# A change to a kernel

A Trainium2 kernel in raw Bass. Each change is traced through the code before it is run; then its result is given, and at the end why.

## The inputs

From the reference program:

~~~python
D_MODEL = 1024
BATCH = 1
SEQ = 256
DEPTH = 2
CHUNK = 64
N_MIXERS = 2
POOL_WINDOWS = (2, 4, 8, 16)
POOL_GROUPS = len(POOL_WINDOWS)
POOL_GW = D_MODEL // POOL_GROUPS
N_HEADS = 16
HEAD_DIM = D_MODEL // N_HEADS
LEFT_CHUNKS = 8
BAND_CHUNKS = LEFT_CHUNKS + 1
BAND = BAND_CHUNKS * CHUNK
REL_CLIP = 256
D_FF = 2816
CONV_W = 3
N_A = (DEPTH + 1) // 2
N_B = DEPTH // 2
EPS = 1e-6
DEPTH_2 = 1
RET_HEADS = 8
RET_DK = 64
RET_DV = 128
RET_CHUNK = 128
ROPE_BASE = 10000.0
SB_HEADS = 8
SB_DH = 64
SB_BLOCK = 128
PEER_HEADS = 8
N_KEYS = 128
N_EXPERTS = N_KEYS * N_KEYS
PEER_TOPK = 16
PEER_DKEY = 256
PEER_CHUNK = 128
RET_QK = RET_HEADS * RET_DK
RET_V = RET_HEADS * RET_DV
SB_W = SB_HEADS * SB_DH
IN_SIZES = (RET_QK, RET_QK, RET_V, RET_V, SB_W, SB_W, SB_W, D_MODEL, D_MODEL)
IN_WIDTH = sum(IN_SIZES)
_drawn_inputs = setup_inputs
def setup_inputs(seed=0):
    out = dict(first_inputs(seed))
    for name, value in second_inputs(seed + 1).items():
        if name != "x":
            out[name + "_2"] = value
    return out
def setup_inputs(seed=0):
    import zlib
    import numpy as np
    out = dict(_drawn_inputs(seed))
    spreads = {}
    factors = {'attn_q_norm': 8.0,
     'attn_k_norm': 8.0,
     'attn_rel_bias': 3.495,
     'ffn_conv_b': 3.16,
     'norm_attn_2': 3.824,
     'ret_q_norm_2': 7.126,
     'ret_k_norm_2': 7.228,
     'ret_group_norm_2': 20.917,
     'sb_q_norm_2': 32.76,
     'sb_k_norm_2': 30.467,
     'norm_ffn_2': 28.128}
    for name, (base, spread) in spreads.items():
        noise = np.random.default_rng([zlib.crc32(name.encode()), seed]).standard_normal(out[name].shape)
        drawn = base * np.exp(spread * noise) if base else spread * noise
        out[name] = __import__('jax').numpy.asarray(drawn.astype(out[name].dtype))
    for name, factor in factors.items():
        out[name] = (out[name] * factor).astype(out[name].dtype)
    return out
~~~

## The kernel

This version passes the check below. Parts that the changes do not touch are left out, as marked.

~~~python
import math
from contextlib import ExitStack
import numpy as np
import concourse.bass as bass
from concourse import mybir
F = mybir.dt.float32
R = mybir.dt.float32r
U32 = mybir.dt.uint32
B16 = mybir.dt.bfloat16
ALU = mybir.AluOpType
ACT = mybir.ActivationFunctionType
AX = mybir.AxisListType.X
T = 256
D = 1024
KD = D // 128
FF = 2816
JF = FF // 128
# ... lines 18 to 80 left out
ATT, MIX, PQ, UP, WP = AT["qk", 8], AT["sqk", 0], AT["pq", 0], AT["u", 0], AT["w", 0]
# ... lines 82 to 86 left out
NSP = 64
ND = T - NSP
DENSE = slice(NSP, T)
PAIRED = slice(NSP, 128)
# ... lines 91 to 137 left out
TAKEN += [("v", j) for j in range(EARLY_SUMS, NSP)]
N_EARLY = NSP + EARLY_SUMS
TAKE_SLOT = {ROUTED + 93 * e // (N_EARLY - 1): TAKEN[e] for e in range(N_EARLY)}
DOT_SLOT = {c: j for c, (kind, j) in TAKE_SLOT.items() if kind == "u"}
SUM_SLOT = {2 + 5 * (j - EARLY_SUMS) // 2: j for j in range(EARLY_SUMS, NSP)}
# ... lines 143 to 153 left out
def c128(i):
    return slice(128 * i, 128 * i + 128)
def head_rows(a):
    return slice(64 * a, 64 * a + 64)
# ... lines 158 to 164 left out
def build(nc, wall, par, con, xt, rel, keys, utab, out):
    ctx = ExitStack()
    with ctx:
        def sb(name, shape, dt=F, where=None):
            return (where or ctx).enter_context(nc.sbuf_tensor(name, shape, dt))
        def sem(name):
            return ctx.enter_context(nc.semaphore(name))
        XT = sb("XT", [128, KD, T])
        RAW = sb("RAW", [128, NRAW, BLK])
        WH, WL = sb("WH", [128, NSPLIT, BLK], R), sb("WL", [128, NSPLIT, BLK], R)
        PAR, COM = sb("PAR", [128, NPAR]), sb("COM", [128, NCOMMON])
# ... lines 176 to 178 left out
        bank = [ctx.enter_context(nc.psum_tensor(f"ps{i}", [128, 512], F)) for i in range(8)]
        IDENT, ONE = COM[:, 0:128], COM[:, 128:129]
# ... lines 181 to 183 left out
        def acc(m, first=0):
            return bank[first + m // 2][:, (m % 2) * T:(m % 2) * T + T]
# ... lines 186 to 190 left out
        HH, HL = sb("HH", [128, KD, T], R, early), sb("HL", [128, KD, T], R, early)
        SQN = sb("SQN", [128, KD, T], F, early)
# ... lines 193 to 204 left out
        with ExitStack() as ph:
            B = sb("B", [128, 16, 384], F, ph)
            Q, K = sb("Q", [128, KD, T], F, ph), sb("K", [128, KD, T], F, ph)
# ... lines 208 to 210 left out
            AH, AL = sb("AH", [128, KD, T], R, ph), sb("AL", [128, KD, T], R, ph)
        with ExitStack() as ph:
            MASK, TRI, ONES = (sb(n, [128, 128], F, ph) for n in ("MASK", "TRI", "ONES"))
# ... lines 214 to 219 left out
            RG, GA, GB = (sb(n, [128, KD, T], F, ph) for n in ("RG", "GA", "GB"))
# ... lines 221 to 230 left out
            RTH, RTL = sb("RTH", [128, KD, T], R, ph), sb("RTL", [128, KD, T], R, ph)
        early.close()
        with ExitStack() as ph:
# ... lines 234 to 236 left out
            RB = sb("RB", [128, 4, T], B16, ph)
            RB3 = sb("RB3", [128, T], F, ph)
            IREP = sb("IREP", [128, 128, 2], B16, ph)
            OH2 = sb("OH2", [128, 2, 512], B16, ph)
            OHS = sb("OHS", [128, 4096], B16, ph)
            GT_ = sb("GT_", [128, 2, T], F, ph)
            GG = sb("GG", [128, NGG, 448], R, ph)
            UB, VB = sb("UB", [128, NGET, D], F, ph), sb("VB", [128, NGET, D], F, ph)
            XS, YS = sb("XS", [128, D], F, ph), sb("YS", [128, D], F, ph)
            IDXU, IDXV = sb("IDXU", [128, NSP], U32, ph), sb("IDXV", [128, NSP], U32, ph)
# ... lines 247 to 252 stand in the diff
        ONEH = OHS[:, :].rearrange("p (s a w i t) -> p s a w i t", s=2, a=4, w=2, t=2)
        OH2 = OH2[:, :, :].rearrange("p s (w i t) -> p s w i t", w=2, t=2)
        top = 128 * ND
        def scratch(m, n):
# ... lines 257 to 269 left out
        SMALL = scratch(1, 1440)[:, 0, :].bitcast(B16)
# ... lines 271 to 285 left out
        s_x, s_hh, s_hl, s_sq, s_sum, s_n1, s_ms, s_pw, s_iv, s_bc, s_rn, s_acc = (sem(n) for n in (
            "s_x", "s_hh", "s_hl", "s_sq", "s_sum", "s_n1", "s_ms", "s_pw", "s_iv", "s_bc", "s_rn", "s_acc"))
        s_const, s_bs, s_xb, s_pn, s_pm = (sem(n) for n in ("s_const", "s_bs", "s_xb", "s_pn", "s_pm"))
        s_v0, s_a1, s_v1, s_cv, s_silu, s_srn, s_v3, s_gh, s_gl = (sem(n) for n in (
            "s_v0", "s_a1", "s_v1", "s_cv", "s_silu", "s_srn", "s_v3", "s_gh", "s_gl"))
# ... lines 291 to 297 left out
        s_z, s_zc, s_zb, s_zx, s_zl, s_zn, s_zs, s_zt, s_za, s_ze, s_zv, s_sbh, s_sbl = (sem(n) for n in (
            "s_z", "s_zc", "s_zb", "s_zx", "s_zl", "s_zn", "s_zs", "s_zt", "s_za", "s_ze", "s_zv", "s_sbh", "s_sbl"))
# ... lines 300 to 302 left out
        s_xin, s_xn, s_qt, s_scm, s_sc, s_route, s_gt, s_rtr = (sem(n) for n in (
            "s_xin", "s_xn", "s_qt", "s_scm", "s_sc", "s_route", "s_gt", "s_rtr"))
        s_cand = sem("s_cand")
        d_u, d_v = ([sem(f"{n}{i}") for i in range(NGET)] for n in ("d_u", "d_v"))
        s_zero, s_xe, s_xsp, s_xs, s_idx, s_dot, s_act, s_wgt, s_vs, s_half, s_ys, s_mlow = (sem(n) for n in (
            "s_zero", "s_xe", "s_xsp", "s_xs", "s_idx", "s_dot", "s_act", "s_wgt", "s_vs", "s_half", "s_ys",
# ... lines 309 to 340 left out
        def sync_program(sp):
            sp.dma_start(PAR[:, :], par).then_inc(d_par, 16)
            for k in range(4):
                two = slice(2 * k, 2 * k + 2)
                sp.dma_start(XT[:, two, :], xt[:, two, :]).then_inc(d_x[k], 16)
            sp.dma_start(COM[:, :], con[:, 0:NCOMMON]).then_inc(d_con, 16)
            for b in range(N_BLOCKS):
                if b in SPARE:
                    continue
                if b in (WP - 1, WP + 2):
                    first = WP + (b > WP)
                    sp.wait_ge(s_bt, NQUAD - 1 + SPARE[first])
                    sp.dma_start(raw(first), wall[first]).then_inc(d_first[SPARE[first]], 16)
# ... lines 354 to 364 left out
                if b == MIX + 5:
                    sp.wait_ge(s_x, 32)
                    for name, t in (("mask", MASK), ("tri", TRI), ("ones", ONES)):
# ... lines 368 to 382 left out
            sp.dma_start(out[0, 0:NSP, :], YS[0:NSP, :]).then_inc(d_out, 16)
# ... lines 384 to 386 left out
            sp.dma_start(out[0, PAIRED, :].rearrange("t (k c) -> t k c", k=2), XO[0:NSP, 0:2, :]).then_inc(d_out, 16)
# ... lines 388 to 390 left out
        def pool_program(pool):
# ... lines 392 to 415 left out
            def ffn(l):
                for j in range(JF):
                    q = JF * l + j
# ... lines 419 to 468 left out
            pool.memset(ZERO[:, :], 0.0).then_inc(s_zero, 1)
            pool.wait_ge(s_zero, 1)
            pool.memset(YS[NSP:128, :], 0.0).then_inc(s_zero, 1)
            pool.wait_ge(s_zero, 2)
# ... lines 473 to 482 left out
        def scalar_program(act):
            def high(b):
                wait_raw(act, b)
                wait_place(act, b)
                act.activation(halves(b)[0], raw(b), ACT.Copy).then_inc(s_hi, 1)
            def enter(r):
                b0 = ENTRY[r]
                def square(m):
                    act.activation(SQN[:, m, :], XT[:, m, :], ACT.Square).then_inc(s_sq, 1)
                if r:
                    act.wait_ge(s_n1, r)
                for m in range(KD):
# ... lines 495 to 500 left out
                    act.activation(HH[:, m, :], XT[:, m, :], ACT.Identity, scale=par_col(GAIN[r], m)).then_inc(s_hh, 1)
# ... lines 502 to 524 left out
            for m in range(KD):
                act.activation(XT[:, m, :], XT[:, m, :], ACT.Identity, bias=BS[:, m:m + 1]).then_inc(s_xb, 1)
# ... lines 527 to 535 left out
            def ffn(l):
                def conv_now(j):
                    act.wait_ge(s_v0, JF * l + j + 1)
                    act.activation(FC[:, j % 2, :], FG[:, j % 2, :], ACT.Identity, bias=par_col(f"conv_b{l}", j),
                                   scale=par_col(f"conv{l}", 44 + j)).then_inc(s_a1, 1)
                def silu(j):
                    act.wait_ge(s_cv, JF * l + j + 1)
                    act.activation(FS[:, j % 2, :], FC[:, j % 2, :], ACT.Silu).then_inc(s_silu, 1)
                def product_high(j):
                    if j >= 3:
                        act.wait_ge(s_blk, AT[f"out{l}", j - 3] + 1)
                    act.wait_ge(s_v3, JF * l + j + 1)
                    act.activation(FH[:, j % 3, :], FP[:, j % 2, :], ACT.Copy).then_inc(s_gh, 1)
# ... lines 549 to 578 left out
            def group_copied(g):
                for t_ in range(2):
                    if g == 3:
                        act.wait_ge(s_nt, 4)
                    act.activation(NAT[:, 1, t_, :], bank[NAT_BANK[g][t_]][:, :], ACT.Copy).then_inc(s_nq, 1)
            def group_taken(g, dst, gain):
                for i in range(2):
                    act.wait_ge(s_nt, 2 * g + i + 1)
                    o, src = dst[:, 2 * i:2 * i + 2, :].rearrange("p k t -> p (k t)"), bank[NTR_BANK[g][i]][:, :]
                    if gain is None:
                        act.activation(o, src, ACT.Copy).then_inc(s_nev, 1)
                    else:
                        act.activation(o, src, ACT.Copy, scale=par_col(gain)).then_inc(s_nev, 1)
# ... lines 592 to 598 left out
            def weights_copied(m):
                for a in range(2):
                    act.wait_ge(s_ptr, 2 * m + a + 1)
                    act.activation(PT[:, 2 * m + a, :], bank[PTR_BANK[a]][:, 0:384], ACT.Copy).then_inc(s_pt, 1)
            def values_high(g):
                act.wait_ge(s_at, g + 1)
                act.activation(AH[:, 2 * g:2 * g + 2, :].rearrange("p k t -> p (k t)"), bank[PV_BANK[g]][:, :],
                               ACT.Copy).then_inc(s_ah, 1)
# ... lines 607 to 632 left out
            def stick_copied(m):
                if m >= 2:
                    act.wait_ge(s_zv, m - 1)
                for a in range(2):
                    act.wait_ge(s_z, 2 * m + a + 1)
                    act.activation(ZS[:, m % 2, 384 * a:384 * a + 384], bank[Z_BANK[m][a]][:, 0:384], ACT.Copy,
# ... lines 639 to 652 left out
            def stick_high(m):
                act.wait_ge(s_zv, m + 1)
                act.activation(SBH[:, m, :], bank[Z_BANK[m][0]][:, 0:T], ACT.Copy).then_inc(s_sbh, 1)
            def retention_taken(m):
# ... lines 657 to 661 left out
                act.activation(LS[:, m % 2, 0:512], bank[2][:, :], ACT.Copy).then_inc(s_uc, 1)
            def retention_high(m):
                for a in range(2):
                    h = 2 * m + a
                    act.wait_ge(s_ug, h + 1)
                    act.activation(RTH[:, h, :], LS[:, m % 2, T * a:T * a + T], ACT.Copy).then_inc(s_rth, 1)
            for n in range(3, 71):
# ... lines 669 to 709 left out
                if n in RBR_SLOT:
# ... lines 711 to 714 left out
                    act.activation(MH[:, m % 3, :], RP[:, m % 2, :], ACT.Copy).then_inc(s_gh, 1)
            enter(5)
            def query(k):
                act.wait_ge(s_blk, PQ + k + 1)
                src = bank[6 if k == 2 else 4 + k if k < 2 else 4 + (k + 1) % 2]
                act.activation(QT[:, k, :], src[:, 0:T], ACT.Copy).then_inc(s_qt, 1)
# ... lines 721 to 742 left out
            def met(i, n):
                act.wait_ge(s_mm, i + 1)
                src = bank[7 - i % 2][:, :].rearrange("p (t c) -> p c t", t=4)
                act.activation(BIG3[:, n:128, 4 * i:4 * i + 4], src[:, n:128, :], ACT.Copy).then_inc(s_mc, 1)
            def weighted(i):
# ... lines 748 to 750 left out
                for t in range(4):
                    j = NSP + 4 * i + t
                    ins = act.activation(ONEH[:, i % 2, 3, t // 2, :, t % 2], OH2[:, i % 2, t // 2, :, t % 2], ACT.Copy,
                                         scale=RB3[:, j:j + 1])
                ins.then_inc(s_pp, 1)
            def residual_taken():
                act.wait_ge(s_xin, 1)
                for k in range(2):
                    act.activation(YS[0:NSP, 512 * k:512 * k + 512], bank[7][64 * k:64 * k + 64, :], ACT.Copy).then_inc(s_xe, 1)
            def sparse_x_taken():
                act.wait_ge(s_xsp, 1)
                for k in range(2):
                    act.activation(XS[:, 512 * k:512 * k + 512], bank[7 - k][:, :], ACT.Copy).then_inc(s_xs, 1)
            for k in range(2):
                query(k)
            for l in range(3, 16):
                query(l - 1)
                if l == 4:
                    residual_taken()
                if l == 7:
                    sparse_x_taken()
# ... lines 772 to 776 left out
            def activations_high(c):
                if c >= NGG:
                    act.wait_ge(s_blk, WP + c - NGG + 1)
                act.activation(GG[:, c % NGG, 0:64], BIG3[:, c, 0:64], ACT.Copy)
                act.activation(GG[:, c % NGG, 256:448], BIG3[:, c, :], ACT.Copy).then_inc(s_gh, 1)
# ... lines 782 to 785 left out
            for c in range(128):
                if c:
# ... lines 788 to 801 left out
                    if j % GROUP == GROUP - 1 and j < NSP - 1:
# ... lines 803 to 806 left out
            activated(NSP // GROUP - 1)
            act.wait_ge(s_tmg, tmg_of(127) + 1)
            activations_high(2)
            for c in range(127):
# ... lines 811 to 814 left out
                if c == 122:
                    act.wait_ge(s_vs, NSP)
                    act.activation(XS[0:NSP, :], YS[NSP:128, :], ACT.Copy).then_inc(s_half, 1)
            for k in range(2):
                act.wait_ge(s_acc, 12 + k + 1)
                act.activation(UB[0:NSP, 0, 512 * k:512 * k + 512], bank[k][64:128, :], ACT.Copy).then_inc(s_mlow, 1)
            act.wait_ge(s_acc, 15)
            act.activation(XO[:, 2, :], bank[2][:, :], ACT.Copy).then_inc(s_mlow, 1)
            act.wait_ge(s_blk, N_BLOCKS)
            act.activation(XO[:, 3, :], bank[3][:, :], ACT.Copy).then_inc(s_mlow, 1)
        def tensor_program(pe):
            def mm(o, l, r, start, stop):
                return pe.matmul(o, l, r, start=start, stop=stop, skip_group_check=True)
# ... lines 828 to 831 left out
            def project(b, o, hi, lo, nk=KD, base=0, per_k=None, done_k=None):
                wh, wl = halves(b)
                for k in range(nk):
                    if per_k is not None:
                        pe.wait_ge(s_hl, per_k + k + 1)
                    c = slice(base + 128 * k, base + 128 * k + 128)
# ... lines 838 to 841 left out
            def block(b, o, hi=HH, lo=HL, per_k=None, done_k=None):
                wait_low(pe, b)
                project(b, o, hi, lo, KD, 0, per_k, done_k).then_inc(s_blk, 1)
            def direct(b, o):
                wait_raw(pe, b)
                for k in range(KD):
                    ins = mm(o, raw(b)[:, c128(k)], XT[:, k, DENSE], k == 0, k == KD - 1)
                ins.then_inc(s_blk, 1)
            def accumulate(b, hi, lo, first=False, free=None, at=0):
                wait_low(pe, b)
                wh, wl = halves(b)
                for m in range(KD):
                    if free is not None and m % 2 == 0:
# ... lines 855 to 864 stand in the diff
                        pe.wait_ge(*made[1])
                    for m in range(m0, m0 + n):
                        ins = mm3(acc(m, first), wh[:, c128(m)], wl[:, c128(m)], *ops[i], False, i == 1)
                    if m == 7:
                        ins.then_inc(s_blk, 1)
                    elif i:
                        ins.then_inc(s_acc, 1)
            def natural(b, kb, two, per_k=None):
                wait_low(pe, b)
                wh, wl = halves(b)
                for k2 in range(2):
                    if per_k is not None:
                        pe.wait_ge(s_hl, per_k + 2 * kb + k2 + 1)
                    for t_ in range(2):
                        k, c = 2 * kb + k2, slice(512 * k2, 512 * k2 + 512)
                        ins = mm3(bank[two[t_]][:, :], HH[:, k, c128(t_)], HL[:, k, c128(t_)], wh[:, c], wl[:, c],
                                  k == 0, k == KD - 1)
                ins.then_inc(s_blk, 1)
            def norm_sum(r, o):
                pe.wait_ge(s_sum, 4 * r + 4)
                mm(o[:, 0:1], SQN[:, 0, c128(0)], ONE, True, True)
                mm(o[:, 1:2], SQN[:, 0, c128(1)], ONE, True, True).then_inc(s_n1, 1)
            def norm_spread(r, o):
                pe.wait_ge(s_iv, 4 * r + 4)
                mm(o[:, c128(0)], SM[0][:, 0:1].to_broadcast([128, 128]), IDENT, True, True)
                mm(o[:, c128(1)], SM[0][:, 1:2].to_broadcast([128, 128]), IDENT, True, True).then_inc(s_bc, 1)
            def enter(r):
# ... lines 892 to 894 left out
                for k in range(KD + 2):
                    if k < KD:
                        pe.wait_ge(s_hl, 8 * r + k + 1)
                    if k == 2:
                        wait_low(pe, b0 + 1)
                    for b, o, i in ((b0, bank[4], k), (b0 + 1, bank[5], k - 2)):
                        if 0 <= i < KD:
                            wh, wl = halves(b)
# ... lines 903 to 911 stand in the diff
                wait_low(pe, half)
                pe.wait_ge(s_hl, 8)
                for t_ in range(2):
                    for g2 in range(2):
                        g, o = 2 * half + g2, 256 * g2
                        for k in range(2):
                            c = slice(512 * g2 + 256 * k, 512 * g2 + 256 * k + 256)
                            ins = mm3(bank[t_ + 2 * half][:, o:o + 256], HH[:, 2 * g + k, c128(t_)],
                                      HL[:, 2 * g + k, c128(t_)], WH[:, half, c], WL[:, half, c],
# ... lines 921 to 923 left out
            for m in range(KD):
# ... lines 925 to 927 left out
                mm(o[:, 0:T], ZN[:, 0, c128(m)], WIN[:, g, 0:T], True, False)
                mm(o[:, 128:T], ZN[:, 1, c128(m)], WIN[:, g, T:384], False, True).then_inc(s_pm, 1)
            enter(1)
            def ffn(l):
                base = JF * l
                def out_block(j):
                    pe.wait_ge(s_gl, base + j + 1)
                    accumulate(AT[f"out{l}", j], FH[:, j % 3, :], FL[:, j % 3, :], j == 0)
                for j in range(1, JF):
                    if j >= 2:
                        pe.wait_ge(s_v3, base + j - 1)
                    block(AT[f"val{l}", j], bank[5 + 2 * (j % 2)][:, 0:T])
                    if j < JF - 1:
                        pe.wait_ge(s_v0, base + j)
                        block(AT[f"gate{l}", j + 1], bank[4 + 2 * ((j + 1) % 2)][:, 0:T])
                    if j < JF - 2:
# ... lines 944 to 950 stand in the diff
                    pe.wait_ge(s_rr, 4 * (g - 6) + 4)
                    pe.wait_ge(s_nsq, 2 * g + 2)
                elif g in SCALED:
                    pe.wait_ge(s_nsc, 2 * SCALED[g] + 2)
# ... lines 955 to 965 left out
                for i in range(2):
                    for j in range(4):
                        ins = pe.transpose(bank[NTR_BANK[g][i]][:, c128(j)], nat[:, g % 2, j % 2, c128(2 * i + j // 2)], IDENT)
# ... lines 969 to 977 left out
            def turn(m):
# ... lines 979 to 981 left out
                for a in range(2):
                    for i in range(3):
                        ins = pe.transpose(bank[PTR_BANK[a]][:, c128(i)], SS[:, 2 * m + a, c128(i)], IDENT)
# ... lines 985 to 998 left out
            def values_turned(g):
                pe.wait_ge(s_an, g + 1)
                for i in range(4):
                    ins = pe.transpose(bank[PV_BANK[g]][:, c128(i)], NSQ[:, 0, g % 2, c128(i)], IDENT)
# ... lines 1003 to 1008 left out
            for n in range(31):
# ... lines 1010 to 1028 left out
                else:
                    accumulate_last(b, [(AH[:, m, :], AL[:, m, :]) for m in (6, 7)], [(s_al, 4), (s_al, 4)], 4)
# ... lines 1031 to 1046 left out
            def stick_scores(m):
                pe.wait_ge(s_nev, 12)
                if m == 0:
                    pe.wait_ge(s_rn, 3)
                    pe.wait_ge(d_mid, 96)
                if m >= 2:
                    pe.wait_ge(s_sbl, m - 1)
                for a in range(2):
                    o, r = bank[Z_BANK[m][a]], head_rows(a)
                    mm(o[:, 0:T], SK[r, m, 0:128], SQ[r, m, :], True, False)
                    mm(o[:, T:384], SK[r, m, 128:T], SQ[r, m, 128:T], False, False)
# ... lines 1058 to 1065 stand in the diff
                    o, n2 = bank[Z_BANK[m][a]], NS[:, m % 2, 384 * a:384 * a + 384]
                    mm(o[:, 0:T], TRI[:, :], n2[:, 0:T], True, False)
                    mm(o[:, 128:T], ONES[:, :], n2[:, T:384], False, False)
                    mm(o[:, T:384], TRI[:, :], n2[:, T:384], False, True).then_inc(s_zt, 1)
            def stick_values(m):
# ... lines 1071 to 1088 left out
            def retention_values(m):
# ... lines 1090 to 1093 left out
                for a in range(2):
                    h, o, st = 2 * m + a, T * a, ZS[:, m % 2, 384 * a:384 * a + 384]
                    mm(bank[2][:, o:o + T], RV[:, 0, c128(h)], st[:, 0:T], True, False)
                    ins = mm(bank[2][:, o + 128:o + T], RV[:, 1, c128(h)], st[:, T:384], False, True)
# ... lines 1098 to 1108 left out
            def retention_turn(m):
                pe.wait_ge(s_hinv, 4 * m + 4)
                for k in range(2):
                    ins = pe.transpose(bank[7][0:2, T + 128 * k:T + 128 * k + 128], MS[m % 2][0][:, k, :], IDENT)
                ins.then_inc(s_htr, 1)
            def retention_spread(m):
# ... lines 1115 to 1119 left out
                for a in range(2):
                    mm(bank[3][:, T * a:T * a + T], SELR[0:2, c128(a)], MTH[0:2, :], a == 0, False)
                    ins = mm(bank[3][:, T * a:T * a + T], SELR[0:2, c128(a)], MTL[0:2, :], False, a == 1)
                ins.then_inc(s_hsel, 1)
            for n in range(71):
# ... lines 1125 to 1163 left out
                elif n < 70:
                    m = 5 if n == 69 else (n - 58) // 2
                    pe.wait_ge(s_gl, 2 * JF + m + 1)
                    accumulate(b, MH[:, m % 3, :], ML[:, m % 3, :], m == 0)
                else:
                    accumulate_last(b, [(MH[:, m % 3, :], ML[:, m % 3, :]) for m in (6, 7)],
                                    [(s_gl, 2 * JF + 7), (s_gl, 2 * JF + 8)])
# ... lines 1171 to 1185 left out
                for m in range(4):
# ... lines 1187 to 1191 left out
                    elif u == 3:
                        retention_sums(m)
                    elif u == 6:
                        retention_turn(m)
# ... lines 1196 to 1221 stand in the diff
                pe.wait_ge(s_qt, 4 * q4 + 4)
                for t_ in range(2):
                    if q4 == 1:
                        pe.wait_ge(s_xs, 1 + t_)
                    elif q4:
                        pe.wait_ge(s_sc, 2 * q4 - 1 + t_)
                    elif t_ == 0:
                        pe.wait_ge(s_xe, 2)
                    for l in range(4 * q4, 4 * q4 + 4):
                        ins = mm(bank[7 - t_][:, c128(l % 4)], QT[:, l, c128(t_)], KEY[:, l % 2, :], True, True)
                    ins.then_inc(s_scm, 1)
            def route_turn(t_):
                pe.wait_ge(s_gt, 3 * t_ + 3)
                pe.wait_ge(s_sc, 8)
                for i, src in enumerate((I1F, I2F, GT)):
                    ins = pe.transpose(bank[7][:, c128(i)], src.rearrange("p a b -> p (a b)"), IDENT)
                ins.then_inc(s_rtr, 1)
            def gate_matmuls(i):
# ... lines 1240 to 1244 left out
                for t in range(4):
                    for p in range(3):
                        ins = mm(o[:, c128(t)], ONEH[:, i % 2, 0, t // 2, :, t % 2], ONEH[:, i % 2, p + 1, t // 2, :, t % 2],
                                 p == 0 and t == 0, p == 2)
                ins.then_inc(s_bt, 1)
            for l in range(3, 16):
                pe.wait_ge(s_qt, l - 2 if l == 3 else 2 if l == 4 else l - 1)
                block(PQ + l, bank[4 + (l + 1) % 2][:, 0:T])
                if l == 3:
                    sparse_residual()
                if l == 6:
                    sparse_x()
                if l in (4, 8, 12):
                    key_scores(l // 4 - 1)
            for c in range(128):
                if c < 2:
                    pe.wait_ge(s_qt, 15 + c)
# ... lines 1262 to 1272 left out
            for c in range(128):
                pe.wait_ge(s_gl, 2 * JF + 8 + c + 1)
# ... lines 1275 to 1278 left out
                for k in range(2):
                    d = slice(512 * k, 512 * k + 512)
# ... lines 1281 to 1284 left out
                for k in range(2):
                    d = slice(512 * k, 512 * k + 512)
# ... lines 1287 to 1290 left out
        def vector_program(dve):
# ... lines 1292 to 1321 left out
            def enter(r):
                b0 = ENTRY[r]
                def x_low(m):
                    dve.wait_ge(s_hh, 8 * r + m + 1)
                    stt(HL[:, m, :], XT[:, m, :], par_col(GAIN[r], m), HH[:, m, :].bitcast(F), ALU.mult,
                        ALU.subtract).then_inc(s_hl, 1)
                for m in range(KD):
                    if r >= 2:
# ... lines 1330 to 1333 left out
                        tt(XT[:, m, :], XT[:, m, :], acc(m, 4 if r == 3 else 0), ALU.add).then_inc(s_x, 1)
                    elif r == 1:
                        dve.wait_ge(s_xb, m + 1)
                        dve.wait_ge(s_pm, m + 1)
                        stt(XT[:, m, :], bank[(4 + m) % 8][:, 0:T], par_col("pool_scale", m), XT[:, m, :], ALU.mult,
# ... lines 1339 to 1343 left out
                x_low(KD - 1)
# ... lines 1345 to 1362 left out
            def norm_taken(r, o):
                dve.wait_ge(s_bc, SPREAD[r] + 1)
                dve.tensor_copy(RN[:, :], o[:, 0:T]).then_inc(s_rn, 1)
                dve.wait_ge(s_rn, SPREAD[r] + 1)
            enter(0)
            enter(1)
            def ffn(l):
                base = JF * l
# ... lines 1371 to 1373 left out
                def conv(j):
                    s = j % 2
                    dve.wait_ge(s_a1, base + j + 1)
                    stt(FC[:, s, 1:T], FG[:, s, 0:T - 1], par_col(f"conv{l}", 22 + j), FC[:, s, 1:T], ALU.mult,
                        ALU.add).then_inc(s_v1, 1)
                    dve.wait_ge(s_v1, base + j + 1)
                    stt(FC[:, s, 2:T], FG[:, s, 0:T - 2], par_col(f"conv{l}", j), FC[:, s, 2:T], ALU.mult,
                        ALU.add).then_inc(s_cv, 1)
                def product(j):
                    dve.wait_ge(s_srn, base + j + 1)
                    dve.wait_ge(s_blk, AT[f"val{l}", j] + 1)
                    tt(FP[:, j % 2, :], FS[:, j % 2, :], bank[5 + 2 * (j % 2)][:, 0:T], ALU.mult).then_inc(s_v3, 1)
                def product_low(j):
                    s = j % 2
                    dve.wait_ge(s_gh, base + j + 1)
                    tt(FL[:, j % 3, :], FP[:, s, :], FH[:, j % 3, :].bitcast(F), ALU.subtract).then_inc(s_gl, 1)
# ... lines 1390 to 1395 left out
                for j in range(1, JF - 1):
# ... lines 1397 to 1402 left out
                    if j < JF - 2:
                        low(dve, AT[f"gate{l}", j + 1] + 3)
                    product_low(j)
                conv(JF - 1)
                low(dve, AT[f"out{l}", JF - 2])
                product(JF - 1)
                product_low(JF - 1)
                low(dve, AT[f"out{l}", JF - 1])
                low(dve, AT[f"out{l}", JF - 1] + 1)
# ... lines 1412 to 1416 left out
            def group_mean(g, squares):
# ... lines 1418 to 1422 left out
                stt(ms, y, 1.0 / 64, EM[:, :].unsqueeze(2).to_broadcast([128, 2, 8]), ALU.mult, ALU.add).then_inc(s_nms, 1)
# ... lines 1424 to 1440 left out
            def group_scaled(g, nat, src):
                for t_ in range(2):
                    tt(heads(nat[:, g % 2, t_, :]), heads(src[t_]), NR[0][:, g, t_, :].unsqueeze(2).to_broadcast([128, 8, 64]),
# ... lines 1444 to 1475 left out
            for n in range(3, 31):
# ... lines 1477 to 1502 left out
                if n in (10, 12, 16, 18):
                    g = {10: 0, 12: 1, 16: 2, 18: 3}[n]
                    dve.wait_ge(d_tab[g], 16)
                    dve.memset(B[0:64, 4 * g:4 * g + 4, 64:128], -1e30).then_inc(s_mb, 1)
                    dve.memset(B[0:64, 4 * g:4 * g + 4, 320:384], -1e30).then_inc(s_mb, 1)
# ... lines 1508 to 1534 left out
            def rotated(g, t_):
# ... lines 1536 to 1543 left out
                tt(c, src, CG[:, i, t_, :].unsqueeze(1).to_broadcast([128, 8, 64]), ALU.mult).then_inc(s_rc, 1)
                tt(s, src, SG[:, i, t_, :].unsqueeze(1).to_broadcast([128, 8, 64]), ALU.mult).then_inc(s_rs, 1)
# ... lines 1546 to 1549 left out
            def values_centred(half):
                for t_ in range(2):
# ... lines 1552 to 1557 left out
                    stt(v, total.unsqueeze(2).to_broadcast([128, 4, 128]), -1.0 / 128, v, ALU.mult, ALU.add).then_inc(s_vcen, 1)
# ... lines 1559 to 1595 left out
            for n in range(3, 71):
# ... lines 1597 to 1643 left out
                if n in RBR_SLOT:
                    m = RBR_SLOT[n]
                    dve.wait_ge(s_gh, 2 * JF + m + 1)
                    tt(ML[:, m % 3, :], RP[:, m % 2, :], MH[:, m % 3, :].bitcast(F), ALU.subtract).then_inc(s_gl, 1)
# ... lines 1648 to 1708 left out
            def soft_start(t_):
                dve.wait_ge(s_route, nr)
                tt(GT, CV, CV[:, :, 0:1].to_broadcast([128, 8, 16]), ALU.subtract).then_inc(s_gt, 1)
# ... lines 1712 to 1740 left out
            def soft_end(t_):
# ... lines 1742 to 1746 left out
                tt(GT, GT, SMX.unsqueeze(2).to_broadcast([128, 8, 16]), ALU.mult).then_inc(s_gt, 1)
# ... lines 1748 to 1759 left out
            def one_hots(i):
                s = i % 2
                def row(r):
                    return RB[:, r, NSP + 4 * i:NSP + 4 * i + 4].rearrange("p (w t) -> p w t", t=2).unsqueeze(2).to_broadcast(
                        [128, 2, 128, 2])
                keys = IREP[:, :, :].unsqueeze(1).to_broadcast([128, 2, 128, 2])
# ... lines 1766 to 1788 left out
            dve.wait_ge(s_xin, 1)
            for m in range(KD):
                stt(XT[:, m, :], XT[:, m, :], par_col("norm_ffn_2", m), RN[:, :], ALU.mult, ALU.mult).then_inc(s_xn, 1)
            dve.wait_ge(d_iota, 16)
            done(dve.tensor_copy(IREP[:, :, :], IOTA.unsqueeze(2).to_broadcast([128, 128, 2])))
# ... lines 1794 to 1798 left out
            def rows_wanted():
                i1, i2 = (x.rearrange("p h k -> p (h k)") for x in (I1F, I2F))
                for dst, a, b, first in ((IDXU, i1, i2, 0), (IDXV, i2, i1, 128 * WP)):
                    dve.wait_ge(s_route, nr)
                    done(stt(ROW, a, 128.0, b, ALU.mult, ALU.add))
                    if first:
                        dve.wait_ge(s_route, nr)
                        done(dve.tensor_scalar(ROW, ROW, float(first), None, ALU.add))
                    dve.wait_ge(s_route, nr)
                    dve.tensor_copy(dst[0:NSP, :], ROW[0:NSP, 0:NSP]).then_inc(s_idx, 1)
                    dve.tensor_copy(dst[NSP:128, :], ROW[0:NSP, NSP:128]).then_inc(s_idx, 1)
                    dve.wait_ge(s_idx, 4 if first else 2)
            def sparse_gates():
                gt = GT.rearrange("p h k -> p (h k)")
                dve.wait_ge(s_gt, 3)
                done(dve.tensor_copy(GS[0:NSP, :], gt[0:NSP, 0:NSP]))
                done(dve.tensor_copy(GS[NSP:128, :], gt[0:NSP, NSP:128]))
# ... lines 1816 to 1829 left out
            def dot(j):
                dve.wait_ge(d_u[j % NGET], 16 * (j // NGET + 1))
                if j == 0:
                    dve.wait_ge(s_xs, 2)
                u = UB[:, j % NGET, :]
                dve.scalar_tensor_tensor(out=u, in0=u, scalar=1.0, in1=XS[:, :], op0=ALU.mult, op1=ALU.mult,
                                         accum_out=DOTS[:, j:j + 1]).then_inc(s_dot, 1)
            def weights(q):
                g = slice(GROUP * q, GROUP * q + GROUP)
                dve.wait_ge(s_act, q + 1)
                tt(AS[:, g], AS[:, g], GS[:, g], ALU.mult).then_inc(s_wgt, 1)
            def summed(j):
# ... lines 1842 to 1845 left out
                if j == 0:
                    dve.wait_ge(s_xe, 2)
                    dve.wait_ge(s_zero, 2)
                else:
                    dve.wait_ge(s_vs, j)
                stt(YS[:, :], VB[:, j % NGET, :], AS[:, j:j + 1], YS[:, :], ALU.mult, ALU.add).then_inc(s_vs, 1)
            def activations_low(c):
                dve.wait_ge(s_gh, 2 * JF + 8 + c + 1)
                tt(GG[:, c % NGG, 64:256], BIG3[:, c, :], GG[:, c % NGG, 256:448].bitcast(F), ALU.subtract).then_inc(s_gl, 1)
# ... lines 1855 to 1870 left out
            for c in range(127):
# ... lines 1872 to 1877 left out
                if c == 124:
                    dve.wait_ge(s_half, 1)
                    tt(YS[0:NSP, :], YS[0:NSP, :], XS[0:NSP, :], ALU.add).then_inc(s_ys, 1)
            for k in range(2):
                dve.wait_ge(s_mlow, k + 1)
                tt(XO[0:NSP, k, :], bank[k][0:64, :], UB[0:NSP, 0, 512 * k:512 * k + 512], ALU.add).then_inc(s_xo, 1)
# ... lines 1884 to 1897 left out
def _wall(i):
# ... lines 1899 to 1918 left out
    for l in range(2):
        parts[f"gate{l}"] = _cols(i["ffn_w_gate"][l])
        parts[f"val{l}"] = _cols(i["ffn_w_val"][l])
        parts[f"out{l}"] = i["ffn_w_out"][l].reshape(JF, 128, D)
    w = np.empty((N_BLOCKS, 128, BLK), np.float32)
# ... lines 1924 to 1926 left out
def _params(i):
    def two(v):
        return np.concatenate([v, v]).reshape(128, 1)
    def rows(v):
        return np.broadcast_to(v[None, :], (128, 64))
# ... lines 1932 to 1935 left out
    cols += [_vec(i["norm_attn_2"][0]), rows(i["ret_q_norm_2"][0]), rows(i["ret_k_norm_2"][0]),
             _vec(i["ret_group_norm_2"][0]), two(i["sb_q_norm_2"][0]), two(i["sb_k_norm_2"][0]),
             _vec(i["norm_ffn_2"][0])]
    return np.ascontiguousarray(np.concatenate(cols, axis=1))
def _relative(table):
# ... lines 1941 to 1946 stand in the diff
        o, n = CCOL[name]
        c[:, o:o + n] = v
    p = np.arange(128)
    t = np.arange(T)
    put("ident", np.eye(128))
    put("one", 1.0)
    put("ones", -1.0)
    col = np.arange(512)[None, :]
    put("sel1", p[:, None] == col // 128)
    put("tri", np.where(p[:, None] > p[None, :], -1.0, 0.0))
    starts = [sum(LEVELS[u][1] * LEVELS[u][2] for u in range(v)) + k * w for v, (_, n, w) in enumerate(LEVELS) for k in range(n)]
    put("route", np.concatenate([p, starts, np.array([15], np.uint32).view(np.float32)]).astype(np.float32)[None, :])
    now, then = t[None, :], p[:, None]
    win = np.zeros((128, 4, 384))
    for g in range(4):
        w = 2 << g
        seen = (then <= now) & (then > now - w)
        win[:, g, 0:T] = seen / np.minimum(now + 1, w) - (then == now)
        win[:, g, T:384] = (seen / w - (then == now))[:, 0:128]
    put("win", win.reshape(128, 4 * 384))
    qpos = np.concatenate([t, t[128:]])[None, :]
    kpos = p[:, None] + np.concatenate([np.zeros(T), np.full(128, 128)])[None, :]
    diff = qpos - kpos
    put("decay", np.concatenate([np.where(diff >= 0, np.exp(np.log1p(-np.exp2(-5.0 - h)) * np.maximum(diff, 0)), 0.0)
                                 * 0.125 for h in range(8)], axis=1))
    freqs = (10000.0 ** (-np.arange(32, dtype=np.float32) / 32)).astype(np.float32)
    d = np.arange(128) % 64
    pos = (p[:, None] + 128 * (np.arange(128) // 64)[None, :]).astype(np.float32)
# ... lines 1975 to 1981 stand in the diff
    from concourse.bass_utils import run_bass_kernel_spmd
    i = {n: np.asarray(a) for n, a in inputs.items()}
    arrays = {
        "wall": (N_BLOCKS, 128, BLK),
        "par": _params(i),
        "con": _constants(),
        "xt": np.ascontiguousarray(i["x"][0].reshape(T, KD, 128).transpose(2, 1, 0)),
        "rel": _relative(i["attn_rel_bias"][0]),
        "keys": np.ascontiguousarray(np.stack([i["peer_sub_keys_1_2"][0].T, i["peer_sub_keys_2_2"][0].T], axis=1)),
        "utab": np.ascontiguousarray(i["peer_u_2"][0]),
# ... lines 1992 to 1998 left out
    got = r.results[0]["out"]
    return np.ascontiguousarray(got).reshape(1, T, D)
~~~

## The check

Each version is built for the chip and then run in the instruction-level simulator with its race detector on. The run must end, and the outputs must be finite and agree with the reference within bounds. A version can fail by a data race, a semaphore race, a deadlock, NaN or inf, wrong values, a read of memory that it has not written, or a refusal by the build. The simulator fills memory that was never written with NaN and refuses most reads of bytes that still belong to an earlier tile. The race detector takes semaphore waits and drains, with what follows from them, as order. Queue order serves between TensorE's matmuls and transposes, except in the row-tile case below; on another engine it does not order a compute instruction's write after an earlier compute instruction's read, whatever the distance. It also counts as data races, when nothing orders them, two engines on one PSUM bank and 32-partition quadrant, reads included; two matmuls from different row tiles of one tiling mode into one bank and quadrant; and two Pool instructions in which different Q7 cores both read or both write the same 16 partitions, the cores being counted from each operand's start partition. A wait on an engine's compute instruction covers its earlier compute instructions. Most reads of SBUF or PSUM bytes last written under another tensor's name are refused, padding included.

## Change 1, to the kernel above

~~~diff
--- before.py
+++ after.py
@@ -247,6 +247,7 @@
             GS, DOTS, AS = (sb(n, [128, NSP], F, ph) for n in ("GS", "DOTS", "AS"))
             ZERO = sb("ZERO", [128, 64], F, ph)
         MROT = GB[:, :, :].rearrange("p k t -> p (k t)").rearrange("p (g t c) -> p g t c", g=2, t=2)
+        MASKB, IDENTB = MASK[:, 0:64].bitcast(B16), MASK[:, 64:128].bitcast(B16)
         IOTA, STARTS, FIFTEEN = ROUTE[:, 0:128], ROUTE[:, 128:144], ROUTE[:, 144:145].bitcast(U32)
         BIG3 = BIG[:, :].rearrange("p (c t) -> p c t", t=ND)
         XO = XT[:, :, :].rearrange("p k t -> p (k t)").rearrange("p (b c) -> p b c", b=4)
@@ -855,10 +856,13 @@
                         free(m // 2)
                     ins = mm3(acc(m, at), wh[:, c128(m)], wl[:, c128(m)], hi, lo, first and m % 2 == 0, False)
                 ins.then_inc(s_blk, 1)
-            def accumulate_last(b, ops, made, first=0):
+            def accumulate_last(b, ops, made, first=0, ahead=4):
                 wait_low(pe, b)
                 pe.wait_ge(*made[0])
-                for i, m0, n in ((0, 0, 4), (1, 0, 2), (0, 4, 2), (1, 2, 2), (0, 6, 2), (1, 4, 2), (1, 6, 2)):
+                pieces = ((0, 0, 4), (1, 0, 2), (0, 4, 2), (1, 2, 2), (0, 6, 2), (1, 4, 2), (1, 6, 2))
+                if ahead == 6:
+                    pieces = ((0, 0, 6), (1, 0, 2), (1, 2, 2), (0, 6, 2), (1, 4, 2), (1, 6, 2))
+                for i, m0, n in pieces:
                     wh, wl = halves(b + i)
                     if i and m0 == 0:
                         wait_low(pe, b + 1)
@@ -903,9 +907,25 @@
                             ins = mm3(o[:, 0:T], wh[:, c128(i)], wl[:, c128(i)], HH[:, i, :], HL[:, i, :], i == 0, i == KD - 1)
                             if i == KD - 1:
                                 ins.then_inc(s_blk, 1)
+                if r == 5:
+                    residual_upper()
                 norm_sum(r, b1)
                 block(b0 + 2, bank[6][:, 0:T])
+                if r == 5:
+                    residual_paired()
                 norm_spread(r, b2)
+            def turned(o, x, start, stop):
+                return pe.matmul(o, x, IDENT, start=start, stop=stop, is_transpose=True, skip_group_check=True)
+            def residual_upper():
+                for k in (2, 3):
+                    for m in range(4):
+                        turned(bank[k][:, c128(m)], XT[:, 4 * (k - 2) + m, 128:T], m == 0, False)
+            def residual_paired():
+                pe.wait_ge(s_zero, 1)
+                for k in (0, 1):
+                    for m in range(4):
+                        turned(bank[k][0:64, c128(m)], XT[:, 4 * k + m, PAIRED], m == 0, False)
+                    mm(bank[k][64:128, 0:64], ZERO[:, :], XT[:, 0, 0:64], True, False)
             pe.wait_ge(d_con, 16)
             norm_sum(0, bank[7])
             for half in range(2):
@@ -944,7 +964,7 @@
                         out_block(j - 1)
                 out_block(JF - 3)
                 accumulate_last(AT[f"out{l}", JF - 2], [(FH[:, j % 3, :], FL[:, j % 3, :]) for j in (JF - 2, JF - 1)],
-                                [(s_gl, base + j + 1) for j in (JF - 2, JF - 1)])
+                                [(s_gl, base + j + 1) for j in (JF - 2, JF - 1)], 0, 6)
             ffn(0)
             def group_turned(g, nat):
                 if g >= 6:
@@ -1058,8 +1078,8 @@
             def stick_masked(m):
                 for a in range(2):
                     o = bank[Z_BANK[m][a]]
-                    mm(o[:, 0:128], IDENT, MASK[:, :], False, True)
-                    mm(o[:, T:384], IDENT, MASK[:, :], False, True).then_inc(s_z, 1)
+                    mm(o[:, 0:128], IDENTB, MASKB, False, True)
+                    mm(o[:, T:384], IDENTB, MASKB, False, True).then_inc(s_z, 1)
             def stick_later(m):
                 pe.wait_ge(s_zn, m + 1)
                 for a in range(2):
@@ -1196,26 +1216,17 @@
                     elif u == 7:
                         retention_spread(m)
             enter(5)
-            for k in (2, 3):
-                for m in range(4):
-                    mm(bank[k][:, c128(m)], XT[:, 4 * (k - 2) + m, 128:T], IDENT, m == 0, False)
-            pe.wait_ge(s_zero, 1)
-            for k in (0, 1):
-                for m in range(4):
-                    mm(bank[k][0:64, c128(m)], XT[:, 4 * k + m, PAIRED], IDENT, m == 0, False)
-                mm(bank[k][64:128, :], ZERO[:, :], XT[:, 0:2, :].rearrange("p k t -> p (k t)"), True, False)
             def sparse_residual():
                 pe.wait_ge(s_rn, 4)
-                for k in range(2):
-                    for m in range(4):
-                        ins = mm(bank[7][64 * k:64 * k + 64, c128(m)], XT[:, 4 * k + m, 0:NSP], IDENT, m == 0, True)
+                for m in range(4):
+                    ins = turned(bank[7][:, c128(m)], XT[:, m::4, 0:NSP], m == 0, True)
                 ins.then_inc(s_xin, 1)
             def sparse_x():
                 pe.wait_ge(s_xn, 8)
                 pe.wait_ge(s_sc, 2)
                 for m in range(KD):
-                    for a in range(2):
-                        ins = mm(bank[7 - m // 4][64 * a:64 * a + 64, c128(m % 4)], XT[:, m, 0:NSP], IDENT, m % 4 == 0, True)
+                    ins = turned(bank[7 - m // 4][:, c128(m % 4)], XT[:, m, 0:NSP].unsqueeze(1).to_broadcast([128, 2, NSP]),
+                                 m % 4 == 0, True)
                 ins.then_inc(s_xsp, 1)
             def key_scores(q4):
                 pe.wait_ge(d_key, 16)
@@ -1941,6 +1952,9 @@
     q = np.arange(128)[:, None]
     at = np.concatenate([256 + q - np.arange(128)[None, :], 384 + q - np.arange(T)[None, :]], axis=1)
     return np.ascontiguousarray(table[:, at].transpose(1, 0, 2))
+def _bf16_pairs(v):
+    upper = (np.ascontiguousarray(v, np.float32).view(np.uint32) >> 16).astype(np.uint32)
+    return (upper[:, 0::2] | (upper[:, 1::2] << 16)).view(np.float32)
 def _constants():
     c = np.zeros((128, NCON), np.float32)
     def put(name, v):
@@ -1975,7 +1989,8 @@
     ang = (pos * freqs[d % 32][None, :]).astype(np.float32).astype(np.float64)
     put("cos", np.cos(ang))
     put("sin", np.where(d < 32, 1.0, -1.0)[None, :] * np.sin(ang))
-    put("mask", np.where(p[:, None] < p[None, :], 0.0, -1e30))
+    later = np.where(p[:, None] < p[None, :], 0.0, -1e30)
+    put("mask", np.concatenate([_bf16_pairs(later), _bf16_pairs(np.eye(128))], axis=1))
     return c
 def kernel(**inputs):
     import concourse.bacc as bacc
~~~

### Trace

1. The hunks, in order.
 - Names: `MASKB` and `IDENTB` are bf16 views of `MASK[:, 0:64]` and `MASK[:, 64:128]`.
 - `accumulate_last`: new `ahead`; with 6, a different piece order over banks 0-3, `s_blk`, `s_acc`.
 - PE `enter(r)`: for r = 5, `residual_upper` (banks 2, 3) before `norm_sum`, and `residual_paired` (banks 0, 1, `s_zero`) before `norm_spread`. Both use `turned`, a transposing matmul. The zero product shrinks from 512 to 64 columns.
 - `ffn`: passes `0, 6`.
 - `stick_masked`: bf16 operands into the `Z_BANK` banks.
 - After `enter(5)`: old residual code removed; `sparse_residual` and `sparse_x` become 128-row transposes in banks 7 and 6.
 - Host: `_bf16_pairs`, and "mask" now holds two packed matrices.

2. Is the packed data right? `upper` is the top 16 bits of each float32. `upper[:, 0::2] | (upper[:, 1::2] << 16)` puts the even column in the low half, which is bf16 element 2i at the lower address. [128,128] becomes [128,64]; two of them give 128 float columns, the old width of "mask". The bits of -1e30 truncate to 0xF149, finite, and a pair 0xF149F149 has exponent 0xE2, not NaN. Identity pairs are 0x00003F80 (a subnormal) or 0x3F800000. The float32 assignment `c[:, o:o + n] = v` and a plain DMA keep them. The views carry the tensor name MASK, so the DMA that fills MASK writes every byte they read. Closed.

3. Is the mask product right? `mm(o[:, 0:128], IDENTB, MASKB, False, True)` gives sum over k of I[k,m]·M[k,n] = M[m,n], in fp32 PSUM. Both operands are bf16, starting at byte offsets 0 and 256 in the tensor. The group was opened by `mm(o[:, 0:T], SK..., True, False)`, so columns 0:T have their bits set; T:384 follows with start False and overwrites, then sets. The mask adds to both. Truncating -1e30 moves it by under one percent, and it still swamps every score. Other readers of MASK, if any, would stand in omitted lines; none is printed.

4. `ahead=6` by hand. Pieces: (0,0,6), (1,0,2), (1,2,2), (0,6,2), (1,4,2), (1,6,2). Operand 0 covers m = 0..5 and 6..7; operand 1 covers 0..7. Every m gets operand 0 before operand 1. Increments: (0,0,6) ends at m=5, i=0, none; then `s_acc`, `s_acc`, `s_blk` at (0,6,2), `s_acc`, `s_blk`. The old order gave acc, acc, blk, acc, blk. The sequence is unchanged.

5. Does DVE meet bank 2 earlier than before? Only operand 0 for m=4,5 moved ahead of `(1,0,2)`, hence before any of this call's `s_acc` increments. No wait lies within piece 0, and the wait `made[1]` stays before (1,0,2). No new cycle and no bank conflict.

6. `residual_upper` in `enter(5)`. Are banks 2 and 3 free? DVE's adds for r = 5 read `acc(m, 0)`, banks 0-3. PE has waited `s_hl` up to 8·5+8 in its k loop. That last increment is from `x_low(KD - 1)`, whose queue position is after all eight adds, and a wait on an engine's compute instruction covers its earlier compute instructions. So both the XT writes and the bank reads are finished. ACT's squares and HH writes only read XT, which is harmless beside PE reads.

7. Could norm work clobber the residual? `norm_sum(r, b1)` and `norm_spread(r, b2)` now run after banks 2 and 3 are filled, and the latter after 0 and 1. The lines assigning b1 and b2 are left out. The PE wait `pe.wait_ge(s_rn, 4)` in `sparse_residual`, just before it overwrites bank 7, fits a spread evacuated from bank 7; b1 stays unseen. Blocks use 4, 5 and 6. Nothing printed puts b1 in 0-3.

8. Transposing matmul as an accumulation seed. `turned(o, x, ...)` passes data as stationary and IDENT as moving; the Trainium skill's "TensorE: Matmul & The Clock Gate" gives out = in.T @ identity. Shapes: x [128,128] gives [128,128]; `XT[:, 4*k+m, PAIRED]` is [128,64] and gives [64,128] into rows 0:64. All fp32 in and out. Would later WP matmuls add onto it? The skill's PSUM page says an fp32 transpose sets the written bits, unlike a 1- or 2-byte one. With m=0 start clears the bank's quadrants; m=1..3 write other columns over clear bits, hence overwrite. The later products add. Closed.

9. The 64-column zero product. `mm(bank[k][64:128, 0:64], ZERO[:, :], XT[:, 0, 0:64], True, False)` has K=128, M=64, N=64. Are columns 64:512 of rows 64:128 stale and accumulated on? start clears bits for the whole 2 KiB bank over quadrants 2 and 3, though it writes only 64 columns. The next product without start overwrites columns 64:511 and adds to zero in 0:63. Rows 0:64 lie in quadrants 0 and 1, so their seeded bits survive, and they were written before. The WP products themselves are left out, but the final reader `bank[k][64:128, :]` takes what they sum, and GG's 0:128 range (high, low) matches 128 output rows by `d` of 512 columns. That closes on the bit rule.

10. Can the earlier `pe.wait_ge(s_zero, 1)` hang? It formerly stood after `norm_spread`, now before it. The cycle would need Pool to await `s_bc` or `s_rn` of round 5 before `pool.memset(ZERO[:, :], 0.0)`. Pool's preceding lines are left out. What PE has already issued by then includes `norm_sum` (`s_n1`) and `block(b0 + 2)` (`s_blk`), so waits on those are met. No printed wait forms the cycle.

11. `sparse_residual`. `XT[:, m::4, 0:NSP]`, for m=0 k in {0,4}, m=3 k in {3,7}: [128,2,64], 128 stationary columns. Row 64k+t of columns c128(m) gets XT[:, 4k+m, t], exactly the old placement, and `residual_taken` reads `bank[7][64*k:64*k+64, :]` into 512k. start at m=0 clears all four quadrants at once; the rest overwrite. Is a two-level stationary pattern legal? Later dims are element steps along the partition (SBUF page), so it is encodable; the builder's shape check is unseen.

12. `sparse_x`. `.unsqueeze(1).to_broadcast([128, 2, NSP])` repeats the 64 tokens: rows 64a+t, columns c128(m%4), bank 7 - m//4, as before. start at m=0 and m=4. The `s_xn` and `s_sc` waits remain. Step-0 stationary is already used by `SM[0][:, 0:1].to_broadcast([128, 128])`.

13. WAR on XT: the moved reads are earlier than `s_xin`, and DVE's `stt(XT...)` waits `s_xin` ≥ 1, which covers earlier PE instructions. `turned` and both residual helpers are defined before any `enter` call runs, so no name is missing.

14. Weighing. No printed line gives a fault. The riskiest access is the seeded transpose followed by accumulation, with the reduced zero product; the bank-and-quadrant clear of `start=True` and fp32 transposes setting bits close it. Residual doubts are Pool's omitted waits, b1's bank, and acceptance of a 3-D stationary operand. The forecast is that the version passes.

Verdict before the run: it passes the check (chance of passing: 77 in 100).

### Result

The version was refused by the build.

~~~text
AssertionError: matmul: the stationary operand (lhsT) lowers to [[2048, 128], [1024, 2], [1, 64]], which must be a [K, M] pattern with exactly one free dimension (got 3 dims including the partition dim); slice or rearrange lhsT so its free dims merge (the compiler back end: "RHS AP can only have one free dimension")
  line 1899, in build: block.tensor(tensor_program)
  line 1265, in tensor_program: sparse_residual()
  line 1222, in sparse_residual: ins = turned(bank[7][:, c128(m)], XT[:, m::4, 0:NSP], m == 0, True)
  line 918, in turned: return pe.matmul(o, x, IDENT, start=start, stop=stop, is_transpose=True, skip_group_check=True)
~~~

## Why change 1 failed

Another version passed the same check. Against the failing version:

~~~diff
--- before.py
+++ after.py
@@ -757,11 +757,13 @@
             def residual_taken():
                 act.wait_ge(s_xin, 1)
                 for k in range(2):
-                    act.activation(YS[0:NSP, 512 * k:512 * k + 512], bank[7][64 * k:64 * k + 64, :], ACT.Copy).then_inc(s_xe, 1)
+                    act.activation(YS[0:NSP, 512 * k:512 * k + 512], bank[k][0:64, :], ACT.Copy).then_inc(s_xe, 1)
             def sparse_x_taken():
                 act.wait_ge(s_xsp, 1)
                 for k in range(2):
-                    act.activation(XS[:, 512 * k:512 * k + 512], bank[7 - k][:, :], ACT.Copy).then_inc(s_xs, 1)
+                    for a in range(2):
+                        ins = act.activation(XS[64 * a:64 * a + 64, 512 * k:512 * k + 512], bank[7 - k][0:64, :], ACT.Copy)
+                    ins.then_inc(s_xs, 1)
             for k in range(2):
                 query(k)
             for l in range(3, 16):
@@ -908,24 +910,18 @@
                             if i == KD - 1:
                                 ins.then_inc(s_blk, 1)
                 if r == 5:
-                    residual_upper()
+                    residual(slice(128, T), 2)
                 norm_sum(r, b1)
                 block(b0 + 2, bank[6][:, 0:T])
                 if r == 5:
-                    residual_paired()
+                    residual(slice(0, 128), 0).then_inc(s_xin, 1)
                 norm_spread(r, b2)
             def turned(o, x, start, stop):
                 return pe.matmul(o, x, IDENT, start=start, stop=stop, is_transpose=True, skip_group_check=True)
-            def residual_upper():
-                for k in (2, 3):
-                    for m in range(4):
-                        turned(bank[k][:, c128(m)], XT[:, 4 * (k - 2) + m, 128:T], m == 0, False)
-            def residual_paired():
-                pe.wait_ge(s_zero, 1)
-                for k in (0, 1):
-                    for m in range(4):
-                        turned(bank[k][0:64, c128(m)], XT[:, 4 * k + m, PAIRED], m == 0, False)
-                    mm(bank[k][64:128, 0:64], ZERO[:, :], XT[:, 0, 0:64], True, False)
+            def residual(tokens, first):
+                for m in range(KD):
+                    ins = turned(bank[first + m // 4][:, c128(m % 4)], XT[:, m, tokens], m % 4 == 0, False)
+                return ins
             pe.wait_ge(d_con, 16)
             norm_sum(0, bank[7])
             for half in range(2):
@@ -1216,17 +1212,16 @@
                     elif u == 7:
                         retention_spread(m)
             enter(5)
-            def sparse_residual():
-                pe.wait_ge(s_rn, 4)
-                for m in range(4):
-                    ins = turned(bank[7][:, c128(m)], XT[:, m::4, 0:NSP], m == 0, True)
-                ins.then_inc(s_xin, 1)
+            def cleared():
+                pe.wait_ge(s_zero, 1)
+                pe.wait_ge(s_xe, 2)
+                for k in range(2):
+                    mm(bank[k][0:64, 0:64], ZERO[:, :], ZERO[:, :], True, False)
             def sparse_x():
                 pe.wait_ge(s_xn, 8)
                 pe.wait_ge(s_sc, 2)
                 for m in range(KD):
-                    ins = turned(bank[7 - m // 4][:, c128(m % 4)], XT[:, m, 0:NSP].unsqueeze(1).to_broadcast([128, 2, NSP]),
-                                 m % 4 == 0, True)
+                    ins = turned(bank[7 - m // 4][0:64, c128(m % 4)], XT[:, m, 0:NSP], m % 4 == 0, True)
                 ins.then_inc(s_xsp, 1)
             def key_scores(q4):
                 pe.wait_ge(d_key, 16)
@@ -1237,7 +1232,7 @@
                     elif q4:
                         pe.wait_ge(s_sc, 2 * q4 - 1 + t_)
                     elif t_ == 0:
-                        pe.wait_ge(s_xe, 2)
+                        pe.wait_ge(s_rn, 4)
                     for l in range(4 * q4, 4 * q4 + 4):
                         ins = mm(bank[7 - t_][:, c128(l % 4)], QT[:, l, c128(t_)], KEY[:, l % 2, :], True, True)
                     ins.then_inc(s_scm, 1)
@@ -1261,8 +1256,8 @@
             for l in range(3, 16):
                 pe.wait_ge(s_qt, l - 2 if l == 3 else 2 if l == 4 else l - 1)
                 block(PQ + l, bank[4 + (l + 1) % 2][:, 0:T])
-                if l == 3:
-                    sparse_residual()
+                if l == 5:
+                    cleared()
                 if l == 6:
                     sparse_x()
                 if l in (4, 8, 12):
~~~

The refused line is `turned(bank[7][:, c128(m)], XT[:, m::4, 0:NSP], m == 0, True)`, where `turned` passes `x` as the stationary operand. `XT` is `[128, KD, T]`, so a partition row is 8·256 = 2048 elements. `m::4` picks two k values 4·256 = 1024 elements apart, and `0:NSP` takes 64 elements at step 1. The result is `[[2048, 128], [1024, 2], [1, 64]]`. The two free dims would merge only if the outer step were 64, so they stay two.

The deciding rule comes from the message: lhsT must be `[K, M]` with exactly one free dimension. The SBUF page's several `step_elem`/`num_elem` pairs describe operands in general and do not state this limit.

The repair drops `sparse_residual` and its call. `residual` transposes `XT[:, m, tokens]`, one free dim of 128, into banks 0 to 3, and signals `s_xin`. `residual_taken` then reads banks 0 and 1, `cleared` resets their rows 0:64, and the `s_rn` wait moves to `key_scores`.

`sparse_x` had a second such operand, likely `[[2048, 128], [0, 2], [1, 64]]` (not run). The passing version uses `XT[:, m, 0:NSP]` and duplicates rows in `sparse_x_taken`. This cures the fault, since no stationary operand with two free dims remains in the changed lines.

On a chip. The build refuses this version, so no program exists and nothing reaches a chip.

The trace in hindsight. Step 11 went wrong. It asked whether "a two-level stationary pattern" is legal, answered "encodable" from the general rule on later dims, and left the builder's shape check as unseen. The stationary operand has its own rule, and the printed code gave the numbers: steps 1024 and 1, counts 2 and 64.

Step 12 compared `XT[:, m, 0:NSP].unsqueeze(1).to_broadcast([128, 2, NSP])` with `SM[0][:, 0:1].to_broadcast([128, 128])`. The latter is one free dim of step 0 and count 128, while the former has two dims that cannot merge, so the comparison supports a step of 0 but not two free dims. It passed over a second such operand; the passing version does not have it.

The replaced code took each `XT[:, 4 * k + m, 0:NSP]` alone, with one free dim. Step 14 named the 3-D stationary operand only as a residual doubt and ranked the seeded transpose as riskier.

To carry over. When a change merges several matmuls by widening the stationary operand with a strided slice or a broadcast, write out its `[step, count]` pairs and check that the free dims merge into one; a pattern encodable for operands in general may still be refused for lhsT.
